# A change to a kernel

A Trainium2 kernel in raw Bass. Each change is traced through the code before it is run; then its result is given, and at the end why.

## The inputs

From the reference program:

~~~python
D_MODEL = 1024
BATCH = 1
SEQ = 512
DEPTH = 2
N_MIXERS = 2
HEAD_DIM = 64
N_HEADS = D_MODEL // HEAD_DIM
ATTN_WIDTH = N_HEADS * HEAD_DIM
ROPE_THETA = 10000.0
NORM_EPS = 1e-6
NSA_KV_HEADS = 2
NSA_GROUP = N_HEADS // NSA_KV_HEADS
NSA_KV_WIDTH = NSA_KV_HEADS * HEAD_DIM
NSA_BRANCHES = 3
CMP_LEN = 32
CMP_STRIDE = 16
CMP_HIDDEN = 256
SLC_LEN = 64
SLC_TOP = 16
WIN_LEN = 512
NSA_IN = ATTN_WIDTH + 6 * NSA_KV_WIDTH + ATTN_WIDTH + NSA_BRANCHES * N_HEADS
SLC_Q_BLOCK = 32
WIN_Q_BLOCK = 128
DIL_PATTERNS = ((128, 1), (512, 4), (2048, 16))
DIL_GROUP_HEADS = (N_HEADS - 2 * (N_HEADS // 3), N_HEADS // 3, N_HEADS // 3)
DIL_IN = 4 * ATTN_WIDTH
DIL_Q_BLOCK = 32
DEPTH_2 = 1
N_Q_HEADS = 8
N_KV_HEADS = 2
Q_PER_KV = N_Q_HEADS // N_KV_HEADS
ATTN_WIDTH_2 = N_Q_HEADS * HEAD_DIM
KV_WIDTH = N_KV_HEADS * HEAD_DIM
WINDOW = 128
ATTN_BLOCK = WINDOW
CONV_WIDTH = D_MODEL - ATTN_WIDTH_2
CONV_K = 3
IN_PROJ_WIDTH = ATTN_WIDTH_2 + 2 * KV_WIDTH + 3 * CONV_WIDTH
def setup_inputs(seed=0):
    out = dict(first_inputs(seed))
    for name, value in second_inputs(seed + 1).items():
        if name != "x":
            out[name + "_2"] = value
    return out
def setup_inputs(seed=0):
    import zlib
    import numpy as np
    out = dict(_drawn_inputs(seed))
    spreads = {}
    factors = {'norm_g': 5.637,
     'ada_b': 4.553,
     'nsa_pe_k': 8.0,
     'nsa_pe_v': 8.0,
     'nsa_ck_w1': 4.466,
     'nsa_ck_w2': 4.407,
     'norm1_g_2': 7.341,
     'q_norm_g_2': 8.0,
     'k_norm_g_2': 8.0,
     'sinks_2': 8.0,
     'attn_out_g_2': 8.0,
     'conv_out_g_2': 8.0,
     'norm2_g_2': 8.0,
     'peer_wq_2': 3.939,
     'peer_subkeys_2': 3.993,
     'peer_u_2': 4.387,
     'peer_v_2': 3.937}
    for name, (base, spread) in spreads.items():
        noise = np.random.default_rng([zlib.crc32(name.encode()), seed]).standard_normal(out[name].shape)
        drawn = base * np.exp(spread * noise) if base else spread * noise
        out[name] = jnp.asarray(drawn.astype(out[name].dtype))
    for name, factor in factors.items():
        out[name] = (out[name] * factor).astype(out[name].dtype)
    return out
~~~

## The kernel

This version passes the check below. Parts that the changes do not touch are left out, as marked.

~~~python
import math
from contextlib import ExitStack
import numpy as np
import concourse.bass as bass
from concourse import mybir
F32 = mybir.dt.float32
F32R = mybir.dt.float32r
U32 = mybir.dt.uint32
I32 = mybir.dt.int32
ALU = mybir.AluOpType
ACT = mybir.ActivationFunctionType
AX = mybir.AxisListType
P = 128
T = 512
D = 1024
TT = T // P
KD = D // P
DH = 64
# ... lines 19 to 21 left out
SCALE = DH ** -0.5
EPS = 1e-6
# ... lines 24 to 43 left out
    at, out = 0, {}
# ... lines 45 to 63 left out
    for _ in range(4):
# ... lines 65 to 81 left out
STREAM = stream()
N_PIECES = len(STREAM)
PIECES = {name: [n for n, other in enumerate(STREAM) if other == name] for name in dict.fromkeys(STREAM)}
V_COLS = 2 * P + 3 * NH
RAW = ("ada", "cmp_w1", "subkeys")
def build(nc, w_stream, consts_in, small_dram, x_in, pos_in, perm_in, u_in, v_in, u_rows, out, gates_dram, gelu_dram):
    ctx = ExitStack()
    with ctx:
        def sb(name, shape, dt=F32):
            return ctx.enter_context(nc.sbuf_tensor(name, shape, dt))
        def sem(name):
            return ctx.enter_context(nc.semaphore(name))
        ps = ctx.enter_context(nc.psum_tensor("ps", [P, 8, 512], F32))
        cst = sb("cst", [P, CONST_W])
        sml = sb("sml", [P, SMALL_W])
        xT = sb("xT", [P, KD, T])
        rope2 = sb("rope2", [P, 2, T])
        mod = sb("mod", [P, 96])
        amp = sb("amp", [P, 4, KD])
        csil = sb("csil", [P, 2, KD])
        norm_rows = sb("norm_rows", [P, 3, T])
        rstd, sdev, var = (norm_rows[:, i, :] for i in range(3))
        ARENA = 24320
        HR_AT, WR_AT = ARENA, ARENA + 2 * KD * T
# ... lines 106 to 109 left out
        def place(name, at, shape, dt=F32):
# ... lines 111 to 113 left out
        h_hi = place("h_hi", HR_AT, [KD, T], F32R)
        h_lo = place("h_lo", HR_AT + KD * T, [KD, T], F32R)
        w_split = place("w_split", WR_AT, [RS, 2, PIECE], F32R)
        ring = place("ring", RING_AT, [R, PIECE])
        def C(name):
            a, b = CONST_AT[name]
            return cst[:, a:b]
        def S(name):
            a, b = SMALL_AT[name]
            return sml[:, a:b]
        def area(at, *shape):
            n = math.prod(shape)
            assert at + n <= ARENA, (at, shape)
            v = arena[:, at:at + n]
            if len(shape) == 2:
                v = v.rearrange("p (a b) -> p a b", b=shape[1])
            elif len(shape) == 3:
                v = v.rearrange("p (a b c) -> p a b c", b=shape[1], c=shape[2])
            return v
        ident = C("ident")
# ... lines 134 to 136 left out
        piece_used = sem("piece_used")
        dve_step = sem("dve_step")
        counts = {"dve": 0}
        step_sem = {"dve": dve_step}
        def note(who, ins, n=1):
            ins.then_inc(step_sem[who], 1)
            counts[who] += 1
            return counts[who]
# ... lines 145 to 165 left out
        def used_of(n):
            return n - sum(a < n for a in ada_list)
# ... lines 168 to 180 left out
        def split_hi(act, n):
            i = split_of[n]
            assert i == Work.hi
            Work.hi += 1
            act.wait_ge(piece_in[n % R], 16 * (n // R + 1 - FIRST_PIECES // R))
            if i >= RS:
                act.wait_ge(piece_used, used_of(split_list[i - RS] + 1))
            act.activation(w_split[:, i % RS, 0, :], ring[:, n % R, :], ACT.Copy).then_inc(hi_done, 1)
# ... lines 189 to 195 left out
        def piece_ready(pe, n):
            while Work.used in ada_place:
                Work.used += 1
            assert n == Work.used, (n, Work.used)
            Work.used += 1
            if n in split_of:
                pe.wait_ge(lo_done, split_of[n] + 1)
                return w_split[:, split_of[n] % RS, :, :]
            pe.wait_ge(piece_in[n % R], 16 * (n // R + 1 - FIRST_PIECES // R))
            return ring[:, n % R, :]
        HI_LO = ((0, 0), (0, 1), (1, 0))
        def feature_unit(pe, n, bank, src, src_ready=None):
# ... lines 208 to 215 left out
        def feature_group(pe, pieces, banks, src, src_ready, order=range(KD), between=None):
# ... lines 217 to 238 left out
        def token_unit(pe, pieces, bank, cols, chunks, src, tokens, bank_free, between=None):
# ... lines 240 to 287 left out
        h_parts = (h_hi, h_lo)
        def keep_busy(pe, bank, n):
            for _ in range(n):
                pe.matmul(ps[:, bank, 3 * P:4 * P], ident, ident, start=True, stop=True)
        def tile_tokens(i):
            return slice(i * P, (i + 1) * P)
# ... lines 294 to 297 left out
        class Since:
            def __init__(self, sem, base):
                self.sem, self.base = sem, base
            def wait(self, eng, n):
                eng.wait_ge(self.sem, self.base + n)
        shared = {}
        def since(name, n):
            s, base = shared.get(name) or (sem(name), 0)
            shared[name] = (s, base + n)
            return Since(s, base)
        def norm_parts(tag, src, dst, sq, units, bank, amps, shifts, parts=None):
# ... lines 309 to 325 left out
            def act_root(act):
                varied.wait(act, 1)
                act.activation(sdev[:, :], var[:, :], ACT.Sqrt).then_inc(rooted.sem, 1)
            def dve_scale(dve):
                summed.wait(dve, 1)
                dve.tensor_scalar(var[:, :], ps[:, bank, :], 1.0 / (units * P), EPS,
                                  ALU.mult, ALU.add).then_inc(varied.sem, 1)
                rooted.wait(dve, 1)
                inverse_root(dve, var[:, :], sdev[:, :], rstd[:, :])
                for k in range(units):
                    dve.scalar_tensor_tensor(out=dst[:, k, :], in0=src[:, k, :], scalar=amps[:, k:k + 1],
                                             in1=rstd[:, :], op0=ALU.mult, op1=ALU.mult).then_inc(scaled.sem, 1)
                    if parts and k >= 2:
                        lower(dve, k - 2)
                if parts:
                    lower(dve, units - 2)
                    lower(dve, units - 1)
# ... lines 343 to 353 left out
            def act_upper(act):
                for k in range(units):
                    scaled.wait(act, k + 1)
                    if shifts is None:
                        ins = act.activation(parts[0][:, k, :], dst[:, k, :], ACT.Copy)
                    else:
                        ins = act.activation(parts[0][:, k, :], dst[:, k, :], ACT.Identity, bias=shifts[:, k:k + 1])
                    ins.then_inc(upper.sem, 1)
# ... lines 362 to 371 left out
        def column_root(dve, v, root, guess, out_):
            n = note("dve", dve.reciprocal(guess, root))
            dve.wait_ge(dve_step, n)
            n = note("dve", dve.tensor_tensor(v, v, guess, ALU.mult))
            dve.wait_ge(dve_step, n)
            n = note("dve", dve.scalar_tensor_tensor(out=v, in0=v, scalar=-0.5, in1=guess, op0=ALU.mult, op1=ALU.mult))
            dve.wait_ge(dve_step, n)
            n = note("dve", dve.scalar_tensor_tensor(out=out_, in0=v, scalar=1.5, in1=guess, op0=ALU.add, op1=ALU.mult))
            dve.wait_ge(dve_step, n)
        class ColumnNorm:
            def __init__(self, at, amps, shifts, banks, gains=None, stored=False):
# ... lines 383 to 386 left out
                else:
                    self.total = area(at, self.sets, T)
                    self.sq = area(at + self.sets * T, 2, self.sets, T)
                    self.totaled = since("col_totaled", (KD - 2) * self.sets)
                self.squared = since("col_squared", KD * self.sets)
                self.summed, self.varied = since("col_summed", 1), since("col_varied", self.sets)
                self.rooted, self.inverted = since("col_rooted", self.sets), since("col_inverted", 1)
# ... lines 394 to 434 stand in the diff
            def pe_sums_stored(self, pe):
                self.squared.wait(pe, KD)
# ... lines 437 to 439 left out
                        mm = pe.matmul(ps[:, 7, at:at + 1], self.sq[:, k, tile_tokens(i)], C("ones")[:, 0:1],
                                       start=(k == 0 or k == KD - 1), stop=(k >= KD - 2))
                mm.then_inc(self.summed.sem, 1)
            def act_root(self, act):
                for s in range(self.sets):
                    self.varied.wait(act, s + 1)
                    act.activation(sdev[:, s * TT:(s + 1) * TT], var[:, s * TT:(s + 1) * TT],
                                   ACT.Sqrt).then_inc(self.rooted.sem, 1)
            def dve_chain(self, dve, between=None):
                def cols(t, s):
                    return t[:, s * TT:(s + 1) * TT]
# ... lines 451 to 478 left out
            def pe_spread(self, pe):
                self.inverted.wait(pe, 1)
                for s in reversed(range(self.sets)):
                    for i in range(TT):
                        mm = pe.matmul(ps[:, self.banks[s], tile_tokens(i)],
                                       rstd[:, s * TT + i:s * TT + i + 1].to_broadcast([P, P]), ident,
                                       start=True, stop=True)
                mm.then_inc(self.spread.sem, 1)
            def dve_scale(self, dve):
                self.spread.wait(dve, 1)
                for k in range(KD + 1):
                    if k < KD:
                        dve.scalar_tensor_tensor(out=ntmp[:, k, :], in0=xT[:, k, :], scalar=self.amps[:, k:k + 1],
                                                 in1=ps[:, self.banks[-1], :], op0=ALU.mult,
                                                 op1=ALU.mult).then_inc(self.scaled.sem, 1)
                    if k >= 1:
                        self.upper.wait(dve, k)
                        dve.scalar_tensor_tensor(out=h_lo[:, k - 1, :], in0=ntmp[:, k - 1, :],
                                                 scalar=self.shifts[:, k - 1:k], in1=h_hi[:, k - 1, :].bitcast(F32),
                                                 op0=ALU.add, op1=ALU.subtract).then_inc(self.done.sem, 1)
            def dve_gain(self, dve):
                for k in range(KD):
                    dve.scalar_tensor_tensor(out=xT[:, k, :], in0=xT[:, k, :], scalar=self.gains[:, k:k + 1],
                                             in1=ps[:, self.banks[0], :], op0=ALU.mult,
                                             op1=ALU.mult).then_inc(self.gained.sem, 1)
            def act_upper(self, act):
                for k in range(KD):
                    self.scaled.wait(act, k + 1)
# ... lines 507 to 512 stand in the diff
# ... lines 513 to 596 left out
            def __init__(self, done, whole):
                self.done, self.whole = done, whole
            def wait(self, eng, r):
                self.done.wait(eng, r + max(0, r - self.whole))
        def rope_direct(n, raw, t1, dst, bank, raw_ready, order=lambda r, x: x, halved=0):
# ... lines 602 to 630 left out
            def wait(eng, i):
                sems[order[i]].wait(eng, sum(o == order[i] for o in order[:i + 1]))
# ... lines 633 to 955 left out
        def attention(tag, block, units, work, finish, finish_pool=None, pe_filler=None, dve_filler=None, ask=0,
# ... lines 957 to 960 left out
            SB, PB, TB = 3, 4, 3
# ... lines 962 to 1106 left out
        for half, branch, i in groups:
# ... lines 1108 to 1182 left out
        def ada_pe(pe, n):
            for chunk in range(3):
                last = (chunk + 1) * KD - 1
                if n == min(next(i for i, a in enumerate(ada_after) if a > last) + 2, len(nsa_units) - 1):
                    ada_chunk(pe, 3 + chunk, ada_sum, 7)
        with phase() as block:
            attention("nsa", block, nsa_units, WORK, nsa_finish, nsa_finish_pool, ada_pe, ada_dve,
                      ada_list[8 * KD - 1] + 1 + R, prob_at=WR_AT + (split_of[out_e] + 2) % RS * 2 * PIECE,
# ... lines 1191 to 1197 stand in the diff
            @block.tensor
            def _(pe):
# ... lines 1200 to 1218 stand in the diff
                    split_hi(act, at + u)
                act_before(act)
                norm.root_table(act)
# ... lines 1222 to 1230 stand in the diff
                    split_lo(pool, at + u)
                if pool_before:
                    pool_before(pool)
                for u in range(3, KD):
# ... lines 1235 to 1240 stand in the diff
                    pe.wait_ge(read, u - 3)
                for i in range(TT):
                    mm = pe.transpose(ps[:, u % 4, i * P:(i + 1) * P], src[:, i, u * P:(u + 1) * P], ident)
                mm.then_inc(done, 1)
        e_t, e_z, e_mod = sem("e_transposed"), sem("e_gated"), sem("e_mod")
        e_hi, e_lo = sem("e_hi"), sem("e_lo")
        with phase() as block:
            def dve5(dve):
                for u in range(KD + 2):
# ... lines 1250 to 1252 left out
                    if u >= 2:
                        k = u - 2
                        dve.wait_ge(e_hi, k + 1)
                        dve.tensor_tensor(h_lo[:, k, :], zs[:, k, :], h_hi[:, k, :].bitcast(F32),
                                          ALU.subtract).then_inc(e_lo, 1)
                dve.tensor_tensor(mod[:, 24:64], ps[:, 7, 24:64], S("adab")[:, 24:64], ALU.add).then_inc(e_mod, 1)
                dve.wait_ge(e_mod, 1)
                dve.scalar_tensor_tensor(out=amp[:, 1, :], in0=mod[:, 32:40], scalar=1.0, in1=S("ng1"),
                                         op0=ALU.add, op1=ALU.mult)
                v = note("dve", dve.scalar_tensor_tensor(out=amp[:, 2, :], in0=mod[:, 56:64], scalar=1.0, in1=S("n1g"),
# ... lines 1263 to 1274 stand in the diff
        kd_pad = place("kd_pad", 8192, [2, KD, T])
# ... lines 1276 to 1279 left out
        Z_FIRST, Z_LAST = 24, 31
        v_turned, v_taken = sem("v_turned"), sem("v_taken")
# ... lines 1282 to 1284 left out
        units6 = [n for name in ("dq", "dk", "dv", "dz") for n in PIECES[name]]
# ... lines 1286 to 1290 left out
        def roped_to(r, half=None):
# ... lines 1292 to 1302 left out
        orders = area(23552, 2 * P + 2 * TT + TT * NH)
# ... lines 1304 to 1306 left out
        with phase() as block:
            @block.sync
            def _(sp):
                sp.dma_start(orders, perm_in).then_inc(orders_in, 16)
                sp.dma_start(pos_i, pos_in.partition_broadcast(P)).then_inc(pos_loaded, 16)
# ... lines 1312 to 1321 stand in the diff
                    if 4 <= u < 20:
# ... lines 1323 to 1325 left out
                    if 17 <= u < 25:
# ... lines 1327 to 1330 left out
                        for i in range(TT):
                            mm = pe.transpose(ps[:, 6 + v % 2, i * P:(i + 1) * P],
                                              vt6[:, v % 2, i * P:(i + 1) * P], ident)
# ... lines 1334 to 1342 stand in the diff
                    act.wait_ge(piece_used, used_of(units6[u] + 1))
                    b = ps[:, u % 4, :]
                    if u < 16:
                        if u >= 4:
                            rope_dil[3].wait(act, u - 3)
                        ins = act.activation(raw6[:, u % 4, :], b, ACT.Copy)
# ... lines 1349 to 1362 left out
            def _(pool):
                for u in range(2, Z_FIRST + 3):
# ... lines 1365 to 1367 left out
                    if 4 <= u < 12:
                        half, at = (u - 4) % 2, (u - 4) // 2 * 2
# ... lines 1370 to 1377 stand in the diff
                    rope_dil[2](dve, r)
                for v in range(8):
                    dve.wait_ge(v_turned, v + 1)
# ... lines 1381 to 1478 left out
        both = area(4416, 48).rearrange("p (l a g c) -> p l a g c", l=2, a=2, g=3)
# ... lines 1480 to 1487 left out
        f_hi, f_lo = sem("f_hi"), sem("f_lo")
        dview = dden.rearrange("p (a b) -> p a b", b=NH)
        nview = dnmax.rearrange("p (a b) -> p a b", b=NH)
        with phase() as block:
# ... lines 1492 to 1583 left out
            def pe8(pe):
# ... lines 1585 to 1598 left out
                for u in range(KD):
# ... lines 1600 to 1606 left out
                    for g, lo, hi in groups:
# ... lines 1608 to 1611 left out
                        for i in range(TT):
                            cols = class_tokens(i) if g else tile_tokens(i)
# ... lines 1614 to 1621 stand in the diff
        v9 = area(10240, TT, P)
# ... lines 1623 to 1626 left out
        cols9 = 2 * TT * 5
# ... lines 1628 to 1634 stand in the diff
        q_sq, q_sum, q_var, q_root, q_norm = sem("q_sq"), sem("q_sum"), sem("q_var"), sem("q_root"), sem("q_norm")
# ... lines 1636 to 1642 left out
        units9 = [n for name in ("q2", "k2", "v2", "cc", "cu", "cb") for n in PIECES[name]]
        ada_sum9 = area(19200, 2, PIECE)
        sine_done = since('added_x', 2)
        with phase() as block:
            @block.sync
            def _(sp):
# ... lines 1649 to 1658 stand in the diff
                    if u >= 3:
                        feature_unit(pe, units9[u], u % 4, h_parts)
# ... lines 1661 to 1663 left out
                    if u == 9:
# ... lines 1665 to 1671 stand in the diff
                            at = (r * TT + i) * 2
                            mm = pe.matmul(ps[:, 6, at:at + 2], sq9[:, r, tile_tokens(i)], C("bones")[:, 0:P:DH],
# ... lines 1674 to 1685 left out
                    if u == 7:
                        n2.gained.wait(pe, KD)
# ... lines 1688 to 1690 left out
                for i in range(TT):
                    for u in range(3):
                        pe.matmul(ps[:, 6, i:i + 1], conv_sq[:, u, tile_tokens(i)], C("ones")[:, 0:1],
# ... lines 1694 to 1702 stand in the diff
                        for i in range(2):
# ... lines 1704 to 1706 left out
                    act.wait_ge(piece_used, used_of(units9[u] + 1))
                    b = ps[:, u % 4, :]
                    if u < 5:
                        act.activation(raw9[:, u, :], b, ACT.Copy).then_inc(ev9["act"].sem, 1)
                        left9(act, u)
                        act.activation(sq9[:, u, :], raw9[:, u, :], ACT.Square).then_inc(q_sq, 1)
                    elif u == 5:
                        act.activation(vt9, b, ACT.Copy).then_inc(ev9["act"].sem, 1)
                        act.wait_ge(q_var, 1)
# ... lines 1716 to 1722 stand in the diff
                    act.activation(conv_sq[:, u, :], conv[:, u, :], ACT.Square).then_inc(g_sq, 1)
            @block.gpsimd
            def _(pool):
                pool.memset(hp[:, :, 0:2], 0.0).then_inc(hp_zero, 1)
                for u in range(2, 18):
# ... lines 1728 to 1730 left out
                    if 8 <= u < 13:
# ... lines 1732 to 1739 stand in the diff
                    ada_piece(dve, 9 * KD + j, ada_sum9)
                dve.wait_ge(q_sum, 1)
                dve.tensor_scalar(va9, ps[:, 6, 0:cols9], 1.0 / DH, EPS, ALU.mult, ALU.add).then_inc(q_var, 1)
# ... lines 1743 to 1813 left out
        g_scaled, g_hi, g_lo = sem("g_scaled"), sem("g_hi"), sem("g_lo")
# ... lines 1815 to 1820 left out
        out_g = PIECES["out2"][0]
# ... lines 1822 to 1825 left out
                mm = pe.matmul(ps[:, 6, 2 * TT + i:2 * TT + i + 1], conv_sq[:, 3, tile_tokens(i)], C("ones")[:, 0:1],
                               start=True, stop=True)
# ... lines 1828 to 1877 left out
        with phase() as block:
# ... lines 1879 to 1886 left out
            def dve11(dve):
# ... lines 1888 to 1893 left out
                for u in range(4):
                    dve.wait_ge(g_hi, 4 + u + 1)
                    dve.scalar_tensor_tensor(out=h_lo[:, u, :], in0=ps[:, u, :], scalar=S("aog")[:, u:u + 1],
                                             in1=h_hi[:, u, :].bitcast(F32), op0=ALU.mult,
                                             op1=ALU.subtract).then_inc(g_lo, 1)
            def pe11(pe):
                pe.wait_ge(g_diag, 4)
                for u in range(4):
                    for i in range(TT):
# ... lines 1903 to 1910 stand in the diff
        scs = area(8192, TT * 16, PK)
        order12 = ["act", "dve"] * 16
        ev12 = {who: since("evacuated_" + who, order12.count(who)) for who in ("dve", "act")}
        left12 = evacuated(order12, ev12)
        k_sum = sem("k_sum")
        units12, sub12 = PIECES["wq"], PIECES["subkeys"][0]
# ... lines 1917 to 1921 left out
        with phase() as block:
            @block.sync
            def _(sp):
                ask_pieces(sp, N_PIECES)
                sp.wait_ge(piece_used, used_of(units12[15] + 1))
                for m in range(RAWS):
# ... lines 1928 to 1937 stand in the diff
                    feature_unit(pe, units12[u], u % 4, h_parts)
# ... lines 1939 to 1950 left out
            def out12(eng, who, u):
                if u < 16:
                    eng.wait_ge(piece_used, used_of(units12[u] + 1))
                    dst = qp[:, u, :]
                else:
                    eng.wait_ge(k_sum, u - 15)
                    s, i, q = (u - 16) // 8, (u - 16) // 2 % 4, u % 2
                    dst = scv[:, i * 4 + s * 2 + q, :]
                if who == "act":
                    eng.activation(dst, ps[:, u % 4, :], ACT.Copy).then_inc(ev12["act"].sem, 1)
                else:
# ... lines 1962 to 1970 stand in the diff
# ... lines 1971 to 1973 left out
            def _(pool):
                for u in range(2, 16):
# ... lines 1976 to 1983 stand in the diff
# ... lines 1984 to 2446 left out
    cols = w.shape[1]
# ... lines 2448 to 2450 left out
        at = k % chunks * cols
# ... lines 2452 to 2494 left out
    spread = (p[:, None] % 32 == p[None, :] // 4).astype(np.float32)
# ... lines 2496 to 2532 left out
    kc, vc, ks, vs_, kw, vw_ = (n[:, D + i * P:D + (i + 1) * P] for i in range(6))
# ... lines 2534 to 2582 left out
~~~

## The check

Each version is built for the chip and then run in the instruction-level simulator with its race detector on. The run must end, and the outputs must be finite and agree with the reference within bounds. A version can fail by a data race, a semaphore race, a deadlock, NaN or inf, wrong values, a read of memory that it has not written, or a refusal by the build. The simulator fills memory that was never written with NaN and refuses most reads of bytes that still belong to an earlier tile. The race detector takes semaphore waits and drains, with what follows from them, as order. Queue order serves between TensorE's matmuls and transposes, except in the row-tile case below; on another engine it does not order a compute instruction's write after an earlier compute instruction's read, whatever the distance. It also counts as data races, when nothing orders them, two engines on one PSUM bank and 32-partition quadrant, reads included; two matmuls from different row tiles of one tiling mode into one bank and quadrant; and two Pool instructions in which different Q7 cores both read or both write the same 16 partitions, the cores being counted from each operand's start partition. A wait on an engine's compute instruction covers its earlier compute instructions. Most reads of SBUF or PSUM bytes last written under another tensor's name are refused, padding included.

## Change 1, to the kernel above

~~~diff
--- before.py
+++ after.py
@@ -394,41 +394,6 @@
                 self.spread, self.scaled = since("col_spread", 1), since("col_scaled", KD)
                 self.upper, self.done = since("col_upper", KD), since("col_done", KD)
                 self.gained = since("col_gained", KD if gains is not None else 0)
-            def root_table(self, act):
-                act.activation(sdev[:, 0:1], C("ones")[:, 0:1], ACT.Sqrt)
-            def act_square(self, act, u, added_x):
-                added_x.wait(act, u + 1)
-                if 3 <= u:
-                    self.totaled.wait(act, (u - 2) * self.sets)
-                for s in range(self.sets):
-                    dst = self.total[:, s, :] if u == 0 else self.sq[:, u % 2, s, :]
-                    if s == 0:
-                        ins = act.activation(dst, xT[:, u, :], ACT.Square)
-                    else:
-                        ins = act.activation(dst, xT[:, u, :], ACT.Square, scale=self.gains[:, u:u + 1])
-                    ins.then_inc(self.squared.sem, 1)
-            def dve_total(self, dve, u):
-                if not 1 <= u < KD - 1:
-                    return
-                if u >= 2:
-                    self.totaled.wait(dve, (u - 1) * self.sets)
-                for s in range(self.sets):
-                    self.squared.wait(dve, u * self.sets + s + 1)
-                    dve.tensor_tensor(self.total[:, s, :], self.total[:, s, :], self.sq[:, u % 2, s, :],
-                                      ALU.add).then_inc(self.totaled.sem, 1)
-            def pe_sums(self, pe):
-                self.totaled.wait(pe, (KD - 2) * self.sets)
-                for s in range(self.sets):
-                    for i in range(TT):
-                        pe.matmul(ps[:, 7, s * TT + i:s * TT + i + 1], self.total[:, s, tile_tokens(i)],
-                                  C("ones")[:, 0:1], start=True, stop=True)
-                for s in range(self.sets):
-                    self.squared.wait(pe, (KD - 1) * self.sets + s + 1)
-                    for i in range(TT):
-                        at = (2 + s) * TT + i
-                        mm = pe.matmul(ps[:, 7, at:at + 1], self.sq[:, (KD - 1) % 2, s, tile_tokens(i)],
-                                       C("ones")[:, 0:1], start=True, stop=True)
-                mm.then_inc(self.summed.sem, 1)
             def act_squares_stored(self, act):
                 for k in range(KD):
                     act.activation(self.sq[:, k, :], xT[:, k, :], ACT.Square).then_inc(self.squared.sem, 1)
@@ -507,6 +472,193 @@
                     act.activation(h_hi[:, k, :], ntmp[:, k, :], ACT.Identity,
                                    bias=self.shifts[:, k:k + 1]).then_inc(self.upper.sem, 1)
         nsq, ntmp = area(0, KD, T), area(KD * T, KD, T)
+        HALVES = (slice(0, T // 2), slice(T // 2, T))
+        BY_HALF, EARLY = 5, 4
+        TURNS = BY_HALF + 2 * (KD - BY_HALF)
+        def turn_of(u, half):
+            return u if u < BY_HALF else BY_HALF + half * (KD - BY_HALF) + u - BY_HALF
+        def turn_tokens(u, half):
+            return slice(0, T) if u < BY_HALF else HALVES[half]
+        def half_unit(pe, w, bank, src, half, ks, ready=None):
+            at = HALVES[half]
+            for k in ks:
+                if ready:
+                    ready.wait(pe, half * KD + k + 1)
+                for a, b in HI_LO:
+                    mm = pe.matmul(ps[:, bank, at], w[:, a, k * P:(k + 1) * P], src[b][:, k, at],
+                                   start=(k + a + b == 0), stop=(k == KD - 1 and a == 1))
+            return mm
+        class TurnNorm:
+            def __init__(self, at, amps, shifts, gains=None):
+                self.amps, self.shifts, self.gains = amps, shifts, gains
+                self.sets = 1 if gains is None else 2
+                self.total = area(at, self.sets, T)
+                self.sq = area(at + self.sets * T, 2, self.sets, T)
+                self.squared = since("col_squared", TURNS * self.sets)
+                self.totaled = since("col_totaled", (TURNS - 1) * self.sets)
+                self.summed, self.varied = since("col_summed", 2), since("col_varied", 2 * self.sets)
+                self.rooted, self.inverted = since("col_rooted", 2 * self.sets), since("col_inverted", 2)
+                self.spread, self.scaled = since("col_spread", 1 + self.sets), since("col_scaled", 2 * KD)
+                self.upper, self.done = since("col_upper", 2 * KD), since("col_done", 2 * KD)
+                self.gained = since("col_gained", KD if gains is not None else 0)
+            def root_table(self, act):
+                act.activation(sdev[:, 0:1], C("ones")[:, 0:1], ACT.Sqrt)
+            def act_square(self, act, u, half, added_x):
+                at = turn_tokens(u, half)
+                added_x.wait(act, turn_of(u, half) + 1)
+                if u >= 3:
+                    self.totaled.wait(act, turn_of(u - 2, half) * self.sets)
+                for s in range(self.sets):
+                    dst = self.total[:, s, at] if u == 0 else self.sq[:, u % 2, s, at]
+                    if s == 0:
+                        ins = act.activation(dst, xT[:, u, at], ACT.Square)
+                    else:
+                        ins = act.activation(dst, xT[:, u, at], ACT.Square, scale=self.gains[:, u:u + 1])
+                    ins.then_inc(self.squared.sem, 1)
+            def dve_total(self, dve, u, half):
+                if u == 0:
+                    return
+                at, n = turn_tokens(u, half), turn_of(u, half)
+                if n >= 2:
+                    self.totaled.wait(dve, (n - 1) * self.sets)
+                for s in range(self.sets):
+                    self.squared.wait(dve, n * self.sets + s + 1)
+                    dve.tensor_tensor(self.total[:, s, at], self.total[:, s, at], self.sq[:, u % 2, s, at],
+                                      ALU.add).then_inc(self.totaled.sem, 1)
+            def tiles(self, half):
+                return range(half * TT // 2, (half + 1) * TT // 2)
+            def pe_sums(self, pe, half):
+                self.totaled.wait(pe, turn_of(KD - 1, half) * self.sets)
+                if half:
+                    self.inverted.wait(pe, half)
+                for s in range(self.sets):
+                    for i in self.tiles(half):
+                        mm = pe.matmul(ps[:, 7, s * TT + i:s * TT + i + 1], self.total[:, s, tile_tokens(i)],
+                                       C("ones")[:, 0:1], start=True, stop=True)
+                mm.then_inc(self.summed.sem, 1)
+            def act_root(self, act, half):
+                for s in range(self.sets):
+                    at = s * TT + half * TT // 2
+                    self.varied.wait(act, half * self.sets + s + 1)
+                    act.activation(sdev[:, at:at + TT // 2], var[:, at:at + TT // 2],
+                                   ACT.Sqrt).then_inc(self.rooted.sem, 1)
+            def dve_chain(self, dve, half, between=None):
+                def cols(t, s):
+                    at = s * TT + half * TT // 2
+                    return t[:, at:at + TT // 2]
+                def bank(s):
+                    return cols(ps[:, 7, :], s)
+                self.summed.wait(dve, half + 1)
+                dve.tensor_scalar(cols(var, 0), bank(0), 1.0 / D, EPS, ALU.mult, ALU.add).then_inc(self.varied.sem, 1)
+                if self.sets == 2:
+                    n = note("dve", dve.tensor_scalar(cols(var, 1), bank(1), 1.0 / D, None, ALU.mult))
+                    dve.wait_ge(dve_step, n)
+                if between:
+                    between()
+                self.rooted.wait(dve, half * self.sets + 1)
+                column_root(dve, cols(var, 0), cols(sdev, 0), bank(4), cols(rstd, 0))
+                if self.sets == 2:
+                    first = bank(5)
+                    n = note("dve", dve.tensor_copy(first, cols(rstd, 0)))
+                    dve.wait_ge(dve_step, n)
+                    for _ in range(2):
+                        n = note("dve", dve.tensor_tensor(cols(var, 1), cols(var, 1), first, ALU.mult))
+                        dve.wait_ge(dve_step, n)
+                    dve.tensor_scalar(cols(var, 1), cols(var, 1), EPS, None, ALU.add).then_inc(self.varied.sem, 1)
+                    self.rooted.wait(dve, half * self.sets + 2)
+                    column_root(dve, cols(var, 1), cols(sdev, 1), bank(4), cols(rstd, 1))
+                    n = note("dve", dve.tensor_tensor(cols(rstd, 1), cols(rstd, 1), first, ALU.mult))
+                    dve.wait_ge(dve_step, n)
+                dve.sem_inc(self.inverted.sem, 1)
+            def spread_bank(self, half):
+                return (3, 6)[half]
+            def pe_spread(self, pe, half):
+                self.inverted.wait(pe, half + 1)
+                for i in self.tiles(half):
+                    at = (self.sets - 1) * TT + i
+                    mm = pe.matmul(ps[:, self.spread_bank(half), tile_tokens(i)],
+                                   rstd[:, at:at + 1].to_broadcast([P, P]), ident, start=True, stop=True)
+                mm.then_inc(self.spread.sem, 1)
+            def scaled_at(self, half, k):
+                if half == 0 and k < EARLY:
+                    return ps[:, k % 3, HALVES[half]]
+                return ntmp[:, k, HALVES[half]]
+            def dve_scale(self, dve, half, k):
+                at = HALVES[half]
+                if k == 0:
+                    self.spread.wait(dve, half + 1)
+                if half == 0 and 3 <= k < EARLY:
+                    self.done.wait(dve, k - 2)
+                dve.scalar_tensor_tensor(out=self.scaled_at(half, k), in0=xT[:, k, at], scalar=self.amps[:, k:k + 1],
+                                         in1=ps[:, self.spread_bank(half), at], op0=ALU.mult,
+                                         op1=ALU.mult).then_inc(self.scaled.sem, 1)
+            def dve_lower(self, dve, half, k):
+                at = HALVES[half]
+                self.upper.wait(dve, half * KD + k + 1)
+                dve.scalar_tensor_tensor(out=h_lo[:, k, at], in0=self.scaled_at(half, k),
+                                         scalar=self.shifts[:, k:k + 1], in1=h_hi[:, k, at].bitcast(F32),
+                                         op0=ALU.add, op1=ALU.subtract).then_inc(self.done.sem, 1)
+            def act_upper(self, act, half, k):
+                self.scaled.wait(act, half * KD + k + 1)
+                act.activation(h_hi[:, k, HALVES[half]], self.scaled_at(half, k), ACT.Identity,
+                               bias=self.shifts[:, k:k + 1]).then_inc(self.upper.sem, 1)
+            def pe_second(self, pe, pieces, banks):
+                first, last = range(0, KD // 2), range(KD // 2, KD)
+                w = [piece_ready(pe, pieces[0])]
+                half_unit(pe, w[0], banks[0], h_parts, 0, first, self.done)
+                self.pe_sums(pe, 1)
+                w.append(piece_ready(pe, pieces[1]))
+                half_unit(pe, w[1], banks[1], h_parts, 0, first, self.done)
+                half_unit(pe, w[0], banks[0], h_parts, 0, last, self.done)
+                self.pe_spread(pe, 1)
+                half_unit(pe, w[1], banks[1], h_parts, 0, last, self.done)
+                w.append(piece_ready(pe, pieces[2]))
+                half_unit(pe, w[2], banks[2], h_parts, 0, range(KD), self.done)
+                half_unit(pe, w[0], banks[0], h_parts, 1, first, self.done)
+                half_unit(pe, w[1], banks[1], h_parts, 1, first, self.done)
+                half_unit(pe, w[0], banks[0], h_parts, 1, last, self.done).then_inc(piece_used, 1)
+                half_unit(pe, w[1], banks[1], h_parts, 1, last, self.done).then_inc(piece_used, 1)
+                half_unit(pe, w[2], banks[2], h_parts, 1, range(KD), self.done).then_inc(piece_used, 1)
+            def pe_gain_spread(self, pe, added_x):
+                added_x.wait(pe, TURNS)
+                for i in range(TT):
+                    mm = pe.matmul(ps[:, 5, tile_tokens(i)], rstd[:, i:i + 1].to_broadcast([P, P]), ident,
+                                   start=True, stop=True)
+                mm.then_inc(self.spread.sem, 1)
+            def act_second(self, act, piece, added_x):
+                self.act_square(act, KD - 1, 1, added_x)
+                self.act_upper(act, 0, EARLY)
+                split_hi(act, piece)
+                self.act_upper(act, 0, EARLY + 1)
+                self.act_root(act, 1)
+                for k in range(EARLY + 2, KD):
+                    self.act_upper(act, 0, k)
+                for k in range(KD):
+                    self.act_upper(act, 1, k)
+            def dve_second(self, dve, add_last):
+                add_last(dve)
+                self.dve_scale(dve, 0, EARLY)
+                self.dve_total(dve, KD - 1, 1)
+                self.dve_scale(dve, 0, EARLY + 1)
+                self.dve_lower(dve, 0, EARLY)
+                self.dve_lower(dve, 0, EARLY + 1)
+                def between():
+                    for k in range(EARLY + 2, KD):
+                        self.dve_scale(dve, 0, k)
+                self.dve_chain(dve, 1, between)
+                for k in range(EARLY + 2, KD):
+                    self.dve_lower(dve, 0, k)
+                for k in range(KD + 1):
+                    if k < KD:
+                        self.dve_scale(dve, 1, k)
+                    if k >= 1:
+                        self.dve_lower(dve, 1, k - 1)
+            def dve_gain(self, dve):
+                self.spread.wait(dve, 3)
+                for k in range(KD):
+                    dve.scalar_tensor_tensor(out=xT[:, k, :], in0=xT[:, k, :], scalar=self.gains[:, k:k + 1],
+                                             in1=ps[:, 5, :], op0=ALU.mult,
+                                             op1=ALU.mult).then_inc(self.gained.sem, 1)
         n0 = ColumnNorm(0, amp[:, 0, :], mod[:, 0:8], (5,), stored=True)
         small_in = sem("small_in")
         silu_done = sem("silu_done")
@@ -1191,7 +1343,17 @@
                       act_filler=nsa_act_filler, pe_ready=nsa_pe_ready, pe_last=ada_pe_last)
         def out_projection(tag, block, at, ready, gate_cols, dve_before, pe_before, act_before, norm,
                            pool_before=None, split_before=0, split_upto=3, order=range(KD), between=None, following=()):
-            added_x = since("added_x", KD)
+            added_x = since("added_x", TURNS)
+            half_used = since("half_used", KD - BY_HALF)
+            def add_x(dve, u, half):
+                tokens = turn_tokens(u, half)
+                if u >= BY_HALF and half == 0:
+                    half_used.wait(dve, u - BY_HALF + 1)
+                else:
+                    dve.wait_ge(piece_used, used_of(at + u + 1))
+                dve.scalar_tensor_tensor(out=xT[:, u, tokens], in0=ps[:, 4 + u % 3, tokens],
+                                         scalar=gate_cols[:, u:u + 1], in1=xT[:, u, tokens],
+                                         op0=ALU.mult, op1=ALU.add).then_inc(added_x.sem, 1)
             @block.sync
             def _(sp):
                 ask_pieces(sp, at + KD + R)
@@ -1200,19 +1362,40 @@
                 if pe_before:
                     pe_before(pe)
                 feature_group(pe, range(at, at + 3), (4, 5, 6), h_parts, ready, order, between)
-                for u in range(3, KD):
+                for u in range(3, BY_HALF):
                     added_x.wait(pe, u - 2)
                     feature_unit(pe, at + u, 4 + u % 3, h_parts)
-                norm.pe_sums(pe)
+                w = {}
+                for u in range(BY_HALF, KD):
+                    added_x.wait(pe, u - 2)
+                    w[u] = piece_ready(pe, at + u)
+                    half_unit(pe, w[u], 4 + u % 3, h_parts, 0, range(KD)).then_inc(half_used.sem, 1)
+                for u in range(BY_HALF, KD):
+                    half_unit(pe, w[u], 4 + u % 3, h_parts, 1, range(KD // 2))
+                    if u == BY_HALF:
+                        norm.pe_sums(pe, 0)
+                    if u == BY_HALF + 1:
+                        norm.pe_spread(pe, 0)
+                    half_unit(pe, w[u], 4 + u % 3, h_parts, 1, range(KD // 2, KD)).then_inc(piece_used, 1)
             @block.vector
             def _(dve):
                 dve_before(dve)
                 for u in range(KD):
-                    dve.wait_ge(piece_used, used_of(at + u + 1))
-                    dve.scalar_tensor_tensor(out=xT[:, u, :], in0=ps[:, 4 + u % 3, :],
-                                             scalar=gate_cols[:, u:u + 1], in1=xT[:, u, :],
-                                             op0=ALU.mult, op1=ALU.add).then_inc(added_x.sem, 1)
-                    norm.dve_total(dve, u)
+                    add_x(dve, u, 0)
+                    norm.dve_total(dve, u, 0)
+                norm.dve_chain(dve, 0)
+                add_x(dve, BY_HALF, 1)
+                norm.dve_scale(dve, 0, 0)
+                norm.dve_total(dve, BY_HALF, 1)
+                norm.dve_scale(dve, 0, 1)
+                norm.dve_lower(dve, 0, 0)
+                add_x(dve, BY_HALF + 1, 1)
+                norm.dve_scale(dve, 0, 2)
+                norm.dve_lower(dve, 0, 1)
+                norm.dve_total(dve, BY_HALF + 1, 1)
+                norm.dve_scale(dve, 0, 3)
+                norm.dve_lower(dve, 0, 2)
+                norm.dve_lower(dve, 0, 3)
             @block.scalar
             def _(act):
                 for u in range(split_before, split_upto):
@@ -1222,9 +1405,16 @@
                 for u in range(KD):
                     if u + 3 < KD:
                         split_hi(act, at + u + 3)
-                    norm.act_square(act, u, added_x)
-                    if 0 <= u - 5 < len(following):
-                        split_hi(act, following[u - 5])
+                    norm.act_square(act, u, 0, added_x)
+                norm.act_root(act, 0)
+                split_hi(act, following[0])
+                norm.act_square(act, BY_HALF, 1, added_x)
+                norm.act_upper(act, 0, 0)
+                norm.act_upper(act, 0, 1)
+                norm.act_square(act, BY_HALF + 1, 1, added_x)
+                norm.act_upper(act, 0, 2)
+                split_hi(act, following[1])
+                norm.act_upper(act, 0, 3)
             @block.gpsimd
             def _(pool):
                 for u in range(split_before, 3):
@@ -1235,6 +1425,7 @@
                     split_lo(pool, at + u)
                 for n in following:
                     split_lo(pool, n)
+            return added_x, lambda dve: add_x(dve, KD - 1, 1)
         def transposes(pe, src, units, read, done):
             for u in range(units):
                 if u >= 4:
@@ -1263,12 +1454,12 @@
                                                          op0=ALU.add, op1=ALU.mult))
                 dve.wait_ge(dve_step, v)
                 dve.tensor_tensor(amp[:, 2, :], amp[:, 2, :], S("fg"), ALU.mult)
-            n1 = ColumnNorm(0, amp[:, 1, :], mod[:, 24:32], (6,))
+            n1 = TurnNorm(0, amp[:, 1, :], mod[:, 24:32])
             def act5(act):
                 for u in range(KD):
                     act.wait_ge(e_z, u + 1)
                     act.activation(h_hi[:, u, :], zs[:, u, :], ACT.Copy).then_inc(e_hi, 1)
-            out_projection("e", block, PIECES["nsa_out"][0], Since(e_lo, 0), mod[:, 16:24], dve5,
+            added1, add_last1 = out_projection("e", block, PIECES["nsa_out"][0], Since(e_lo, 0), mod[:, 16:24], dve5,
                            lambda pe: transposes(pe, ot, KD, e_z, e_t), act5, n1, split_before=2,
                            following=PIECES["dq"][0:2])
         qd, vd = area(0, 8, T), area(4096, TT, D)
@@ -1312,10 +1503,7 @@
                 ask_pieces(sp, units6[Z_FIRST] + 1 + R)
             @block.tensor
             def _(pe):
-                keep_busy(pe, 3, 5)
-                n1.pe_spread(pe)
-                keep_busy(pe, 3, 7)
-                feature_group(pe, units6[0:3], (0, 1, 2), h_parts, n1.done)
+                n1.pe_second(pe, units6[0:3], (0, 1, 2))
                 for u in range(2, Z_FIRST + 1):
                     if u >= 4:
                         left6(pe, u - 4)
@@ -1334,9 +1522,7 @@
                         mm.then_inc(v_turned, 1)
             @block.scalar
             def _(act):
-                n1.act_root(act)
-                split_hi(act, units6[2])
-                n1.act_upper(act)
+                n1.act_second(act, units6[2], added1)
                 for u in range(Z_FIRST + 1):
                     if u + 3 < Z_FIRST + 3:
                         split_hi(act, units6[u + 3])
@@ -1370,8 +1556,7 @@
                         pool.memset(kd_pad[:, half, at:at + 2], 0.0).then_inc(pad_zeroed.sem, 1)
             @block.vector
             def _(dve):
-                n1.dve_chain(dve)
-                n1.dve_scale(dve)
+                n1.dve_second(dve, add_last1)
                 for r in range(16):
                     if r >= 8 and r % 2 == 0:
                         pad_zeroed.wait(dve, r - 6)
@@ -1614,8 +1799,8 @@
                             mm = pe.matmul(ps[lo:hi, u % 4, cols], qd[:, u, i * P + lo:i * P + hi], diag[:, g, i, :],
                                            start=True, stop=True)
                     mm.then_inc(f_t, 1)
-            n2 = ColumnNorm(0, amp[:, 2, :], mod[:, 48:56], (5, 4), S("fg"))
-            out_projection("f", block, PIECES["dil_out"][0], Since(f_lo, 0), mod[:, 40:48], dve8, pe8, act8, n2,
+            n2 = TurnNorm(0, amp[:, 2, :], mod[:, 48:56], S("fg"))
+            added2, add_last2 = out_projection("f", block, PIECES["dil_out"][0], Since(f_lo, 0), mod[:, 40:48], dve8, pe8, act8, n2,
                            split_before=1, split_upto=2, following=PIECES["q2"][0:2])
         raw9, sq9, qn9 = area(0, 5, T), area(2560, 5, T), area(5120, 5, T)
         qr9 = area(7680, 5, T)
@@ -1628,7 +1813,7 @@
         va9, sd9 = area(18952, cols9), area(18992, cols9)
         rs9 = area(21760, 5, T)
         vt9 = area(21248, T)
-        v9_turned = sem("v9_turned")
+        v9_turned = Since(v_turned, 8)
         order9 = ["act"] * 10 + ["dve"] * 8
         ev9 = {who: since("evacuated_" + who, order9.count(who)) for who in ("dve", "act")}
         left9 = evacuated(order9, ev9)
@@ -1649,10 +1834,8 @@
                 ask_pieces(sp, PIECES["cb"][-1] + 1 + R)
             @block.tensor
             def _(pe):
-                keep_busy(pe, 3, 10)
-                n2.pe_spread(pe)
-                keep_busy(pe, 3, 7)
-                feature_group(pe, units9[0:3], (0, 1, 2), h_parts, n2.done)
+                n2.pe_second(pe, units9[0:3], (0, 1, 2))
+                n2.pe_gain_spread(pe, added2)
                 for u in range(1, 18):
                     if u >= 4:
                         left9(pe, u - 4)
@@ -1665,7 +1848,7 @@
                         pe.wait_ge(q_norm, 4)
                         for i in range(TT):
                             mm = pe.transpose(ps[:, 7, i * P:(i + 1) * P], vt9[:, tile_tokens(i)], ident)
-                        mm.then_inc(v9_turned, 1)
+                        mm.then_inc(v9_turned.sem, 1)
                     for r in {3: (0, 1), 4: (2, 3), 5: (4,)}.get(u, ()):
                         pe.wait_ge(q_sq, r + 1)
                         for i in range(TT):
@@ -1694,9 +1877,7 @@
                                   start=(u == 0), stop=(u == 2))
             @block.scalar
             def _(act):
-                n2.act_root(act)
-                split_hi(act, units9[2])
-                n2.act_upper(act)
+                n2.act_second(act, units9[2], added2)
                 for u in range(15):
                     split_hi(act, units9[u + 3])
                     if u == 2:
@@ -1716,7 +1897,7 @@
                         act.activation(sd9, va9, ACT.Sqrt).then_inc(q_root, 1)
                     else:
                         act.activation(ccs[:, u - 6, :], b, ACT.Copy).then_inc(ev9["act"].sem, 1)
-                act.wait_ge(v9_turned, 1)
+                v9_turned.wait(act, 1)
                 act.activation(v9.rearrange("p a b -> p (a b)"), ps[:, 7, :], ACT.Copy)
                 for u in range(3):
                     left9(act, 14 + u)
@@ -1732,8 +1913,7 @@
                         rope_two[1](pool, u - 8)
             @block.vector
             def _(dve):
-                n2.dve_chain(dve)
-                n2.dve_scale(dve)
+                n2.dve_second(dve, add_last2)
                 dve.tensor_scalar(neg_sink[:, :], S("sinks"), -1.0, None, ALU.mult)
                 n2.dve_gain(dve)
                 for j in range(8):
@@ -1903,8 +2083,8 @@
                         mm = pe.matmul(ps[:, u, tile_tokens(i)], o10[:, i, u * P:(u + 1) * P], diag11[:, i, :],
                                        start=True, stop=True)
                     mm.then_inc(g_t, 1)
-            n3 = ColumnNorm(10240, amp[:, 3, :], mod[:, 72:80], (6,))
-            out_projection("g", block, out_g, Since(g_lo, 0), mod[:, 64:72], dve11, None, act11, n3,
+            n3 = TurnNorm(10240, amp[:, 3, :], mod[:, 72:80])
+            added3, add_last3 = out_projection("g", block, out_g, Since(g_lo, 0), mod[:, 64:72], dve11, None, act11, n3,
                            split_before=3, order=(4, 5, 6, 7, 0, 1, 2, 3), between=pe11,
                            following=PIECES["wq"][0:2])
         qp = area(0, 16, T)
@@ -1928,10 +2108,7 @@
                     sp.dma_start(t_raw[:, m, :], u_in[m]).then_inc(t_landed[m], 16)
             @block.tensor
             def _(pe):
-                keep_busy(pe, 3, 5)
-                n3.pe_spread(pe)
-                keep_busy(pe, 3, 7)
-                feature_group(pe, units12[0:3], (0, 1, 2), h_parts, n3.done)
+                n3.pe_second(pe, units12[0:3], (0, 1, 2))
                 for u in range(3, 16):
                     if u >= 4:
                         left12(pe, u - 4)
@@ -1962,9 +2139,7 @@
                     eng.tensor_copy(dst, ps[:, u % 4, :]).then_inc(ev12["dve"].sem, 1)
             @block.scalar
             def _(act):
-                n3.act_root(act)
-                split_hi(act, units12[2])
-                n3.act_upper(act)
+                n3.act_second(act, units12[2], added3)
                 for u in range(32):
                     if u + 3 < 16:
                         split_hi(act, units12[u + 3])
@@ -1976,8 +2151,7 @@
                     split_lo(pool, units12[u])
             @block.vector
             def _(dve):
-                n3.dve_chain(dve)
-                n3.dve_scale(dve)
+                n3.dve_second(dve, add_last3)
                 for u in range(1, 32, 2):
                     for j in {5: range(0, 4), 7: range(4, 8)}.get(u, ()):
                         ada_piece(dve, 11 * KD + j, ada_sum12)
~~~

### Trace

1. The hunks in order.
 - Hunk 1 removes `root_table`, `act_square`, `dve_total` and `pe_sums` from `ColumnNorm`.
 - Hunk 2 adds `HALVES`, `turn_of`, `half_unit` and `TurnNorm`. They touch banks 0-2 (scaled values), 3 and 6 (spread), 5 (gain spread) and 7 (sums), plus the `col_*` semaphores.
 - Hunks 3-7 rework `out_projection`: `added_x` becomes `TURNS` long, `half_used` is new, units 5-7 run as two token halves in banks 6, 4, 5, and part of the norm moves into this phase.
 - Later hunks make n1, n2, n3 `TurnNorm`s, call `pe_second`, `act_second`, `dve_second`, add `pe_gain_spread`, and set `v9_turned = Since(v_turned, 8)`.

2. Numbers. `BY_HALF = 5`, so `TURNS = 5 + 2*3 = 11`. Half 0 of u = 5, 6, 7 is turns 5, 6, 7; half 1 is turns 8, 9, 10. `added_x` stands at turn + 1 after each add. DVE adds turns 0-7 in its first loop, 8 and 9 later in the phase, and 10 through `add_last` in the next one. That makes 11, as declared.

3. Counts of the norm semaphores. `squared` gets one per turn and set, 11*sets. `totaled` gets one per turn after the first, 10*sets. `spread` gets two, plus one from `pe_gain_spread` when sets = 2, and `1 + self.sets` gives 2 and 3. `scaled`, `upper` and `done` get 16 each. All agree with the declarations.

4. Are the square buffers overwritten early? `act_square(7,0)` writes `sq[:,1]`, half 0, after `totaled` reaches 5*sets, which is the total of turn 5, the previous user. `act_square(5,1)` needs turn 3 and `act_square(7,1)` needs turn 8. Halves are disjoint columns. The line `self.totaled.wait(act, turn_of(u - 2, half) * self.sets)` closes this.

5. PE in `out_projection`. Units 0-2 fill banks 4, 5, 6. At u = 3 PE waits `added_x` 1 and reuses bank 4; at u = 4 it waits 2 and reuses bank 5. Then half 0:
 - u = 5 waits 3, bank 6, columns 0-255, `half_used` to 1.
 - u = 6 waits 4, bank 4, `half_used` to 2.
 - u = 7 waits 5, bank 5, `half_used` to 3.
 Each wait covers DVE's read of the bank's previous whole unit, so these first writes are ordered.

6. The next PE line is `half_unit(pe, w[u], 4 + u % 3, h_parts, 1, range(KD // 2))` with u = 5. It writes bank 6, columns 256-511. `ready` is None, so it contains no wait. Who else may be on bank 6? DVE `add_x(dve, 5, 0)` reads `ps[:, 4 + u % 3, tokens]`, which is bank 6, columns 0-255, on all partitions. Its start is gated by `half_used.wait(dve, u - BY_HALF + 1)`, that is 1. Its completion brings `added_x` to 6.

7. Does anything make PE see that completion before the half-1 write? PE's strongest direct wait on `added_x` so far is `added_x.wait(pe, u - 2)` at u = 7, which is 5 and covers turns 0-4 only. Turn 5 needs 6.

8. Could an indirect path give it? The last `piece_ready`, for at+7, waits `lo_done`, which depends on the piece's high part. ACT issues `split_hi(act, at + u + 3)` for at+7 at u = 4, before `norm.act_square(act, 4, 0, added_x)`. ACT's latest prior wait on the adds is then `added_x` 4, from `act_square(3)`. The ring wait and `piece_used` of an earlier piece come from loads and PE itself. No path reaches turn 5. `half_used` runs from PE to DVE, the wrong direction.

9. Do the disjoint columns clear it? The Trainium skill's PSUM page says collisions go by bank and 32-partition quadrant, so disjoint columns of one bank still collide between engines. `add_x` and the matmuls use all 128 partitions. Two half units stand between the release of the DVE read and this PE write, so the overlap may be unlikely in time, but between two engines only semaphore waits and drains, with what follows from them, count as order.

10. The neighbouring banks. After four k of u = 5, `norm.pe_sums(pe, 0)` waits `totaled` at `turn_of(7,0)*sets = 7*sets`, which follows `add_x` of turns 5, 6 and 7. The rest of unit 5, and half 1 of units 6 (bank 4) and 7 (bank 5), are therefore ordered. Only the first 12 half-1 matmuls of unit 5 lie outside. The gap occurs in all three calls (e, f, g).

11. Bank 7. `pe_sums(1)` writes it again after `self.inverted.wait(pe, half)`, so DVE's half-0 chain, which uses bank 7 as scratch, has finished. In half 1 DVE waits `summed` 2. This closes.

12. The early scaled values. k = 0..3 use banks 0, 1, 2, 0. `dve_scale(0,3)` waits `done` 1, after ACT's read of bank 0 and DVE's own lower. In the next phase PE starts bank 0 at `done` 1, while k = 3 also used bank 0. Whether phases end with a barrier is in lines left out, so nothing is concluded.

13. Accumulation flags. Half 1's first matmul has `start=True` and, by the PSUM page, clears the written-bits of the whole bank but not data. Half 0 of that bank is already complete, and `pe_second` also finishes half 0 of each bank before its half 1. Values hold.

14. Can the chain deadlock? DVE `dve_chain(0)` needs `summed` 1, from PE after turn 7, and `rooted`, which ACT gives straight after its squares. DVE `add_x(5,1)` needs `piece_used`, and PE gets there with no further wait after `pe_sums(0)`. PE `pe_spread(0)` needs `inverted` 1, already given by DVE. In the next phase PE's first four k need `done` 4, all from the earlier phase. `pe_sums(1)` needs turn 10, and DVE issues that total before `lower(4)`. `between` scales k = 6, 7 before `rooted`, and ACT's `act_root(1)` comes after `act_upper(0,5)`, which needs only `scaled` 6. No cycle appears; the slot count `RS` is left out.

15. Operands. `dve_scale` has one PSUM input, and `dve_lower` has at most one PSUM input beside SBUF `h_hi`. `column_root` has bank 7 as its single PSUM input in each instruction. PSUM writes are fp32. These are legal.

16. `pe_gain_spread` writes bank 5 after `added_x` 11, the last read of that bank by `add_last`. `dve_gain` waits `spread` 3, which follows PE's `done` 16. `v9_turned` counts above the 8 earlier increments of `v_turned`. Both close.

17. Weighing. The one firm fault is PE's half-1 write of bank 6 for unit 5, with no order after DVE's half-0 read of the same bank and quadrants. It lies in the first `out_projection`. Values, flags, counts and waiting cycles otherwise look sound. The forecast is a data race, as a PSUM bank conflict on bank 6; the remaining chance of passing rests on some order not visible in the printed lines.

Verdict before the run: it fails with a data race (chance of passing: 13 in 100).

### Result

The version failed with a data race.

~~~text
PsumBankConflict: PSUM bank conflict (core 0): PE WRITE(ps) and the earlier DVE READ(ps) both use PSUM bank 6, partitions 0-31, and nothing orders them: the earlier instruction is DVE instruction #556 and engine PE is only synchronized with DVE instructions through #554.
Prior Instruction I-5157 : DVE TensorScalarPtr wait:S[half_used]>=1 out=[dt.float32@xT_set+2560:[[4096, 128], [1, 256]]] in=[dt.float32@ps_set+3072:[[4096, 128], [1, 256]], dt.float32@mod_set+21:[[96, 128], [1, 1]], dt.float32@xT_set+2560:[[4096, 128], [1, 256]]] op0=AluOpType.mult reverse0=False op1=AluOpType.add reverse1=False apply_transpose=False is_tensor_scalar_addr=False is_scalar_tensor_tensor=True is_tensor_tensor_scan=False negate_second_output=False  update:S[added_x]++1
Current Instruction I-5017 :  PE Matmult out=[dt.float32@ps_set+3328:[[4096, 128], [1, 256]]] in=[dt.float32r@h_hi_50_set+256:[[4096, 128], [1, 256]], dt.float32r@w_split_52_set+2048:[[6144, 128], [1, 128]]] start_tensor_calc=True stop_tensor_calc=False tile_size=(128, 128) tile_position=(0, 0) 
~~~

## Trying a fix

Steps 6 to 9 found it: I-5017 opens half 1 of unit 5 at `ps_set+3328`, bank 6; I-5157, DVE #556, is `add_x(dve, 5, 0)`; PE knows only #554. PE needs `added_x` 6. Step 12's bank 0 reuse is a likely similar gap, closed by `done` at `EARLY`.

~~~diff
--- before.py
+++ after.py
@@ -605,4 +605,5 @@
             def pe_second(self, pe, pieces, banks):
                 first, last = range(0, KD // 2), range(KD // 2, KD)
+                self.done.wait(pe, EARLY)
                 w = [piece_ready(pe, pieces[0])]
                 half_unit(pe, w[0], banks[0], h_parts, 0, first, self.done)
@@ -1372,4 +1373,5 @@
                     half_unit(pe, w[u], 4 + u % 3, h_parts, 0, range(KD)).then_inc(half_used.sem, 1)
                 for u in range(BY_HALF, KD):
+                    added_x.wait(pe, turn_of(u, 0) + 1)
                     half_unit(pe, w[u], 4 + u % 3, h_parts, 1, range(KD // 2))
                     if u == BY_HALF:
~~~

The waits for 6, 7 and 8 put each half-0 read of banks 6, 4 and 5 before the half-1 writes, in all three calls. DVE reaches those adds from `half_used` alone and the square chain, so no cycle arises. `done` 4 comes from the earlier phase, so that wait cannot block either. No count or space changes. The remaining risk is a second fault hidden in left-out lines, such as an arena tile over the norm's longer-lived buffers. Chance of passing: 77 in 100.

The patched version passed the check.

The pass confirms that the waits in `out_projection` cure the named conflict; it was not run on a chip. At u = 6 and 7 they repeat order that `pe_sums(pe, 0)` already gives. The `self.done.wait(pe, EARLY)` hunk guesses at left-out phase lines: no run tested it alone or showed a bank 0 fault. If a barrier ends the phase, `done` is already 4 and the wait adds no order. If none does, no printed line keeps PE's write of bank 0 at `done` 1 after the use of that bank for k = 3, and the wait is needed.

## Why change 1 failed

The deciding rule stands in the Trainium skill's PSUM page and in the check: two engines on one bank and 32-partition quadrant conflict, even at disjoint columns.

Before the change each unit filled its bank whole, and DVE read it once. `added_x.wait(pe, u - 2)` covered that read before PE returned to the bank; the halves added a second return without such a wait.

By that page an overlap on a chip raises `PSUM_COLLISION` and can corrupt data. Two half units separate release and write, so actual overlap is unclear; not run.

The trace in hindsight. The forecast before the run was right, and steps 6 to 9 decided it. Step 10 rightly limits the gap to unit 5's first 12 half-1 matmuls.

One slip is in step 1: "Hunks 3-7 rework `out_projection`". Hunks 3 to 6 do; the seventh creates `n1 = TurnNorm(...)` and takes the call's return values. A second is in step 15: `column_root` does not read bank 7 in each instruction, since its first, `dve.reciprocal(guess, root)`, reads SBUF and only writes bank 7; the step's conclusion that the operands are legal stands.

Steps 12 and 14 left the phase barrier and `RS` open. The patched version adds a wait at step 12's place, so its pass does not tell whether bank 0 was already ordered there. It shows no deadlock in the simulator with the `RS` in use.

To carry over. When a change splits one PSUM bank's work into column halves, check that the matmuls for the second half and the other engine's read of the first half are ordered, by a wait of their own or through other waits: disjoint columns of one bank and quadrant still conflict, and a wait sized for the bank's previous user does not cover the new read.
